# A change to a kernel

A Trainium2 kernel in Tile. Each change is traced through the code before it is run; then its result is given, and at the end why.

## The inputs

From the reference program:

~~~python
D_MODEL = 1024
BATCH = 1
SEQ = 512
DEPTH = 1
HEAD_DIM = 64
HEADS_PER_GROUP = 4
ATTN_PAIRS = ((128, 1), (512, 4), (2048, 16))
N_GROUPS = 3
N_ATTN_HEADS = N_GROUPS * HEADS_PER_GROUP
ATTN_WIDTH = N_ATTN_HEADS * HEAD_DIM
ATTN_OUT_WIDTH = HEADS_PER_GROUP * HEAD_DIM
ATTN_BLOCK = 128
ALIBI_MAX_EXP = 8.0
CONF_WIDTH = 768
CONF_KERNEL = 31
SC_WIDTH = 768
SC_KERNEL = 3
N_BRANCHES = 3
D_FF = 2816
FFN_KERNEL = 3
NORM_EPS = 1e-6
IN_WIDTHS = (ATTN_WIDTH, ATTN_WIDTH, ATTN_WIDTH, CONF_WIDTH, CONF_WIDTH, SC_WIDTH, SC_WIDTH, SC_WIDTH, N_BRANCHES * D_MODEL)
IN_WIDTH = 3 * ATTN_WIDTH + 2 * CONF_WIDTH + 3 * SC_WIDTH + N_BRANCHES * D_MODEL
kernel_name = 'hybrid_dilated_attn_conformer_shortconv_block'
_first_inputs = setup_inputs
_narrow_inputs = setup_inputs
~~~

The reference program's inputs, by name, type and shape:

~~~text
x: float32 [1, 512, 1024]
norm1_g: float32 [1, 1024]
w_in: float32 [1, 1024, 9216]
conf_dw_w: float32 [1, 31, 768]
conf_dw_b: float32 [1, 768]
conf_ln_g: float32 [1, 768]
conf_ln_b: float32 [1, 768]
w_conf_out: float32 [1, 768, 1024]
sc_dw_w: float32 [1, 3, 768]
w_sc_out: float32 [1, 768, 1024]
w_attn_out: float32 [1, 256, 1024]
w_o: float32 [1, 1024, 1024]
norm2_g: float32 [1, 1024]
w_up: float32 [1, 1024, 5632]
ffn_dw_w: float32 [1, 3, 5632]
w_down: float32 [1, 2816, 1024]
final_g: float32 [1024]
~~~

## The kernel

This version passes the check below.

~~~python
from collections import deque
from contextlib import ExitStack
import numpy as np
import concourse.bass as bass
import concourse.tile as tile
from concourse import mybir
from concourse._compat import with_exitstack
F32 = mybir.dt.float32
F32R = mybir.dt.float32r
AF = mybir.ActivationFunctionType
ALU = mybir.AluOpType
AX = mybir.AxisListType
P = 128
D = 1024
S = 512
KD = D // P
HEADS = 4
HD = 64
CONF = 768
KC = CONF // P
CONF_K = 31
DFF = 2816
KF = DFF // P
EPS = 1e-6
NEG = -1e30
N_HEADS_ALL = 12
UNIT = 8
N_UNITS = 1280
WARM = 10
GAP = 1
BUSY, FREE = 1.9, 3.0
G1, G2 = 0, 8
CW = 16
CB = CW + KC * CONF_K
LG = CB + KC
LB = LG + KC
SW = LB + KC
FW = SW + KC * 3
NPAR = FW + 2 * KF * 3
BRANCHES = (("w_sc_out", 2, KC), ("w_attn_out", 0, 2), ("w_conf_out", 1, KC))
def weight_units():
    aw = CONF // P
    a0, g0 = 18, 18 + aw
    b0, c0, x0 = 30, 36, 42
    gate0 = 48
    u = []
    for j in range(KC):
        for k in range(KD):
            u += [("w_in", k, a0 + j), ("w_in", k, g0 + j)]
    for g in range(3):
        for m in (0, 6):
            for p in range(2):
                u += [("w_in", k, m + 2 * g + p) for k in range(KD)]
        if g == 0:
            for k in range(KD):
                u += [("w_in", k, 12 + p) for p in range(2)]
    for k in range(KD):
        u += [("w_in", k, 14 + p) for p in range(4)]
    for j in range(KC):
        for m in (c0, x0, b0):
            u += [("w_in", k, m + j) for k in range(KD)]
    for name, br, n in BRANCHES:
        for s in range(KD + 1):
            if s < KD:
                u += [("w_in", k, gate0 + br * KD + s) for k in range(KD)]
            if s >= 1:
                u += [(name, k, s - 1) for k in range(n)]
    for j in range(KD):
        u += [("w_o", k, j) for k in range(KD)]
    for j in range(KF):
        for m in (j, KF + j):
            u += [("w_up", k, m) for k in range(KD)]
    for k in range(KF):
        u += [("w_down", k, c) for c in range(KD)]
    assert len(u) == N_UNITS
    return u
def score_bias():
    slopes = np.exp2(-8.0 * np.arange(1, N_HEADS_ALL + 1, dtype=np.float32) / np.float32(N_HEADS_ALL)).astype(np.float32)
    i = np.arange(P)
    out = np.zeros((4, P, 512), np.float32)
    q, k = i[:, None], np.arange(256)[None, :]
    steps = q + P - k
    ok = (steps >= 0) & (steps <= 128)
    for p in range(2):
        for h in range(2):
            b = np.where(ok, -(slopes[2 * p + h] * steps.astype(np.float32)), np.float32(NEG))
            out[p, :, h * 256 : (h + 1) * 256] = b
    s1 = i[:, None] - i[None, :]
    s2 = s1 // 4
    ok1 = (s1 >= 0) & (s1 <= 128)
    ok2 = (s1 >= 0) & (s2 <= 128) & (s1 % 4 == 0)
    for p in range(2):
        for h in range(2):
            b1 = np.where(ok1, -(slopes[4 + 2 * p + h] * (s1 * 4).astype(np.float32)), np.float32(NEG))
            b2 = np.where(ok2, -(slopes[8 + 2 * p + h] * (s2 * 16).astype(np.float32)), np.float32(NEG))
            out[2 + p, :, h * 256 : h * 256 + 128] = b1
            out[2 + p, :, h * 256 + 128 : (h + 1) * 256] = b2
    return out
def selector():
    s = np.zeros((4, 256), np.float32)
    for h in range(4):
        s[h, (h // 2) * 128 + (h % 2) * 64 : (h // 2) * 128 + (h % 2) * 64 + 64] = 1.0
    return s
@with_exitstack
def trunk(ctx: ExitStack, tc: tile.TileContext, xT, wts, par, bias, sel, ident, fg, out):
    nc = tc.nc
    cp = ctx.enter_context(tc.tile_pool(name="cp", bufs=1))
    wp = ctx.enter_context(tc.tile_pool(name="wp", bufs=3))
    tp = ctx.enter_context(tc.tile_pool(name="tp", bufs=62))
    sp = ctx.enter_context(tc.tile_pool(name="sp", bufs=2))
    pp = ctx.enter_context(tc.tile_pool(name="pp", bufs=8, space=bass.MemoryType.PSUM))
    V, A, T = nc.vector, nc.scalar, nc.tensor
    def t512(dt=F32, name="t", w=512):
        return tp.tile([P, w], dt, tag="t", name=name)
    def ps512(name="ps"):
        return pp.tile([P, 512], F32, tag="ps", name=name)
    chunks = {}
    def prep(c, pieces=1, load=True, work=True):
        n = UNIT * P // pieces
        cut = [slice(i * n, (i + 1) * n) for i in range(pieces)]
        if load:
            w32 = wp.tile([P, UNIT * P], F32, tag="w32", name=f"w32_{c}", bufs=4)
            hi = wp.tile([P, UNIT * P], F32R, tag="whi", name=f"whi_{c}", bufs=WB)
            lo = wp.tile([P, UNIT * P], F32R, tag="wlo", name=f"wlo_{c}", bufs=WB)
            for s in cut:
                nc.sync.dma_start(w32[:, s], wts[c][:, s])
            chunks[c] = (hi, lo)
            w32s[c] = w32
        if work:
            hi, lo = chunks[c]
            for s in cut:
                w_split(c, s)
    w32s = {}
    def w_split(c, s):
        hi, lo = (q[:, s] for q in chunks[c])
        A.copy(hi, w32s[c][:, s])
        V.tensor_tensor(out=lo, in0=w32s[c][:, s], in1=hi.bitcast(F32), op=ALU.subtract)
    WB = 4
    AHEAD = 2
    state = {"unit": 0, "prepped": 0}
    def take(n=1):
        u = state["unit"]
        c, o = divmod(u, UNIT)
        assert o + n <= UNIT
        while state["prepped"] <= min(c + AHEAD, N_UNITS // UNIT - 1):
            prep(state["prepped"])
            state["prepped"] += 1
        state["unit"] += n
        hi, lo = chunks[c]
        return hi[:, o * P : (o + n) * P], lo[:, o * P : (o + n) * P]
    def mm3(ps, w, x, first, last):
        T.matmul(ps, w[0], x[0], start=first, stop=False)
        T.matmul(ps, w[0], x[1], start=False, stop=False)
        T.matmul(ps, w[1], x[0], start=False, stop=last)
    ones32 = cp.tile([P, P], F32, name="ones32")
    V.memset(ones32, 1.0)
    ones = cp.tile([P, P], F32R, name="ones")
    A.copy(ones, ones32)
    zero = t512(F32R, "zero")
    V.memset(zero.bitcast(F32), 0.0)
    warm = ps512("warm")
    for _ in range(WARM):
        T.matmul(warm, zero[:, :P], zero, start=True, stop=True)
    par_sb = cp.tile([P, NPAR], F32, name="par_sb")
    def pc(i):
        return par_sb[:, i : i + 1]
    xts = [t512(name=f"xT{k}") for k in range(KD)]
    def load_x(k, eng=nc.sync):
        eng.dma_start(xts[k], xT[k])
    prep(0, 2, work=False)
    load_x(0, nc.scalar)
    nc.scalar.dma_start(par_sb, par)
    load_x(1)
    load_x(2)
    load_x(3)
    prep(1, 1, work=False)
    for k in range(4, KD):
        load_x(k)
    state["prepped"] = 2
    ident_sb = cp.tile([P, P], F32, name="ident_sb")
    nc.sync.dma_start(ident_sb, ident)
    sel32 = cp.tile([4, 256], F32, name="sel32")
    nc.sync.dma_start(sel32, sel)
    sel_sb = cp.tile([4, 256], F32R, name="sel_sb")
    def split(src, name, hi_scale=None):
        hi = t512(F32R, name + "h")
        lo = t512(F32R, name + "l")
        if hi_scale is None:
            A.copy(hi, src)
            V.tensor_tensor(out=lo, in0=src, in1=hi.bitcast(F32), op=ALU.subtract)
        else:
            A.activation(hi, src, AF.Copy, scale=hi_scale)
            V.scalar_tensor_tensor(out=lo, in0=src, scalar=hi_scale, in1=hi.bitcast(F32), op0=ALU.mult, op1=ALU.subtract)
        return hi, lo
    def tt(out, a, b, op):
        V.tensor_tensor(out=out, in0=a, in1=b, op=op)
    def sumup(parts, name):
        acc = t512(name=name + "acc")
        tt(acc, parts[0], parts[1], ALU.add)
        for q in parts[2:]:
            tt(acc, acc, q, ALU.add)
        return split(acc, name + "s")
    def colsum(hi, lo, name):
        ps = ps512(name + "ps")
        T.matmul(ps, ones, hi, start=True, stop=False)
        T.matmul(ps, ones, lo, start=False, stop=True)
        return ps
    def rsqrt_of(ps, n, name):
        a = t512(name=name + "a")
        V.tensor_scalar(out=a, in0=ps, scalar1=1.0 / n, scalar2=EPS, op0=ALU.mult, op1=ALU.add)
        y = t512(name=name + "y")
        A.activation(y, a, AF.Sqrt)
        r = t512(name=name + "r")
        V.reciprocal(out=r, in_=y)
        A.activation(y, r, AF.Square)
        V.scalar_tensor_tensor(out=y, in0=y, scalar=-0.5, in1=a, op0=ALU.mult, op1=ALU.mult)
        V.scalar_tensor_tensor(out=r, in0=y, scalar=1.5, in1=r, op0=ALU.add, op1=ALU.mult)
        return r
    class Queue:
        def __init__(self):
            self.q = deque()
        def add(self, fn, cost=0.7):
            self.q.append((cost, fn))
        credit = 0.0
        def run(self, budget):
            self.credit += budget
            while self.q and self.credit > 0:
                cost, fn = self.q.popleft()
                fn()
                self.credit -= cost
        def drain(self):
            self.run(1e9)
    due = {}
    now = [0]
    starts = deque()
    def later(n, fn):
        due.setdefault(now[0] + n, []).append(fn)
    def slot():
        now[0] += 1
        for fn in due.pop(now[0], ()):
            fn()
        if starts:
            starts.popleft()()
        conv.run(BUSY if due else FREE)
    xg = []
    for k in range(KD):
        w_split(k // 4, slice(k % 4 * 256, (k % 4 + 1) * 256))
        xg.append(split(xts[k], f"xg{k}", pc(G1 + k)))
    A.copy(sel_sb, sel32)
    box = {}
    def squares():
        sq = []
        for k in range(KD):
            q = t512(name=f"sq{k}")
            A.activation(q, xts[k], AF.Square)
            sq.append(q)
        return sumup(sq, "n1")
    def hn_of(k):
        def fn():
            y = t512(name=f"hy{k}")
            V.scalar_tensor_tensor(out=y, in0=xts[k], scalar=pc(G1 + k), in1=box["r1"], op0=ALU.mult, op1=ALU.mult)
            hn[k] = split(y, f"hn{k}")
        return fn
    hn = [None] * KD
    conv = Queue()
    apad = []
    cacc = [None] * KC
    def conf_in(j):
        pa, pg = ps512(f"pa{j}"), ps512(f"pg{j}")
        for k in range(KD):
            wa, wg = take(), take()
            mm3(pa, wa, xg[k], k == 0, k == KD - 1)
            mm3(pg, wg, xg[k], k == 0, k == KD - 1)
        return pa, pg
    def conf_gate(j, pa, pg):
        r1 = box["r1"]
        g = t512(name=f"cg{j}")
        tt(g, pg, r1, ALU.mult)
        A.activation(g, g, AF.Sigmoid)
        a = t512(name=f"ca{j}", w=512 + CONF_K - 1)
        V.memset(a[:, : CONF_K - 1], 0.0)
        av = a[:, CONF_K - 1 :]
        tt(av, pa, r1, ALU.mult)
        tt(av, av, g, ALU.mult)
        apad.append(a)
    def conv_tasks(j):
        def first():
            cacc[j] = t512(name=f"cc{j}")
            V.tensor_scalar(out=cacc[j], in0=apad[j][:, 0:512], scalar1=pc(CW + j * CONF_K), scalar2=pc(CB + j), op0=ALU.mult, op1=ALU.add)
        def tap(t):
            return lambda: V.scalar_tensor_tensor(
                out=cacc[j], in0=apad[j][:, t : t + 512], scalar=pc(CW + j * CONF_K + t), in1=cacc[j], op0=ALU.mult, op1=ALU.add
            )
        return [first] + [tap(t) for t in range(1, CONF_K)]
    conf = [None] * KC
    def ln_tasks():
        def mean_sum():
            parts = sumup(cacc, "lm")
            later(2, lambda: mean(parts))
        def mean(parts):
            ps = colsum(*parts, "lm")
            box["mu"] = t512(name="mu")
            A.activation(box["mu"], ps, AF.Copy, scale=1.0 / CONF)
            for i in range(3):
                later(1 + i, lambda i=i: centre(i))
        def centre(i):
            for j in (2 * i, 2 * i + 1):
                tt(cacc[j], cacc[j], box["mu"], ALU.subtract)
                q = t512(name=f"lq{j}")
                A.activation(q, cacc[j], AF.Square)
                box[f"lq{j}"] = q
            if i == 2:
                later(1, var_sum)
        def var_sum():
            parts = sumup([box[f"lq{j}"] for j in range(KC)], "lv")
            later(2, lambda: var(parts))
        def var(parts):
            box["lr"] = rsqrt_of(colsum(*parts, "lv"), CONF, "lv")
            for i in range(3):
                later(1 + i, lambda i=i: done(i))
        def done(i):
            for j in (2 * i, 2 * i + 1):
                tt(cacc[j], cacc[j], box["lr"], ALU.mult)
                y = t512(name=f"cy{j}")
                A.activation(y, cacc[j], AF.Silu, scale=pc(LG + j), bias=pc(LB + j))
                conf[j] = split(y, f"cf{j}")
        conv.add(mean_sum, 5)
    def perm(ap):
        return ap.rearrange("p (i c) -> p c i", c=4)
    def qk_tile(name, permuted):
        ps = ps512(name)
        for k in range(KD):
            mm3(ps, take(), hn[k], k == 0, k == KD - 1)
        hi, lo = t512(F32R, name + "h"), t512(F32R, name + "l")
        if permuted:
            v4 = lambda t: t.rearrange("p (c i) -> p c i", c=4)
            A.copy(v4(hi), perm(ps))
            tt(v4(lo), perm(ps), v4(hi.bitcast(F32)), ALU.subtract)
        else:
            A.copy(hi, ps)
            tt(lo, ps, hi.bitcast(F32), ALU.subtract)
        return hi, lo
    vt = {}
    U = {}
    stats = {}
    def v_tiles(s, n):
        w = []
        for k in range(KD):
            w.append(take(n // P))
        for t in range(4):
            ps = ps512(f"pv{s}{t}")
            for k in range(KD):
                if s == 0:
                    xh, xl = (q[:, t * P : (t + 1) * P] for q in hn[k])
                else:
                    xh, xl = (perm(q)[:, t] for q in hn[k])
                wh, wl = w[k]
                T.matmul(ps[:, :n], xh, wh, start=k == 0, stop=False)
                T.matmul(ps[:, :n], xl, wh, start=False, stop=False)
                T.matmul(ps[:, :n], xh, wl, start=False, stop=k == KD - 1)
            hi, lo = t512(F32R, f"v{s}{t}h"), t512(F32R, f"v{s}{t}l")
            A.copy(hi[:, :n], ps[:, :n])
            tt(lo[:, :n], ps[:, :n], hi[:, :n].bitcast(F32), ALU.subtract)
            vt[s, t] = (hi, lo)
            if s or t % 2:
                slot()
    def block(s, t, p, qk, nm, l):
        n = 128 if (s == 0 and t == 0) else 256
        sc = t512(name=f"sc{s}{t}{p}")
        scv = sc[:, : 2 * n].rearrange("p (h k) -> p h k", h=2)
        bv = bias_sb[2 * s + p].rearrange("p (h k) -> p h k", h=2)[:, :, 256 - n :]
        for h in range(2):
            ps = ps512(f"psc{s}{t}{p}{h}")
            rows = slice(h * HD, (h + 1) * HD)
            qs = slice(t * P, (t + 1) * P)
            ks = slice(max(t - 1, 0) * P, (t + 1) * P) if s == 0 else qs
            for i, (q, k) in enumerate(qk):
                o = ps[:, :n] if s == 0 else ps[:, i * P : (i + 1) * P]
                qh, ql = q[p][0][rows, qs], q[p][1][rows, qs]
                kh, kl = k[p][0][rows, ks], k[p][1][rows, ks]
                T.matmul(o, qh, kh, start=True, stop=False)
                T.matmul(o, qh, kl, start=False, stop=False)
                T.matmul(o, ql, kh, start=False, stop=True)
            V.scalar_tensor_tensor(out=scv[:, h], in0=ps[:, :n], scalar=HD**-0.5, in1=bv[:, h], op0=ALU.mult, op1=ALU.add)
        c0 = t * 4 + p * 2
        V.tensor_reduce(out=nm[:, c0 : c0 + 2], in_=scv, op=ALU.max, axis=AX.X, negate=True)
        for h in range(2):
            A.activation(scv[:, h], scv[:, h], AF.Exp, bias=nm[:, c0 + h : c0 + h + 1], accum_out=l[:, c0 + h : c0 + h + 1])
        later(GAP, lambda: block_t(s, t, p, n, sc, scv))
    def block_t(s, t, p, n, sc, scv):
        pt = ps512(f"pt{s}{t}{p}")
        nb = n // P
        for h in range(2):
            for b in range(nb):
                T.transpose(pt[:, (b * 2 + h) * P : (b * 2 + h + 1) * P], scv[:, h, b * P : (b + 1) * P], ident_sb)
        w = nb * 256
        hi, lo = t512(F32R, f"pth{s}{t}{p}"), t512(F32R, f"ptl{s}{t}{p}")
        A.copy(hi[:, :w], pt[:, :w])
        tt(lo[:, :w], pt[:, :w], hi[:, :w].bitcast(F32), ALU.subtract)
        later(1, lambda: block_v(s, t, p, nb, hi, lo))
    def block_v(s, t, p, nb, hi, lo):
        po = ps512(f"po{s}{t}{p}")
        for b in range(nb):
            if s == 0:
                vv, co = vt[0, max(t - 1, 0) + b], p * P
            else:
                vv, co = vt[1, t], b * 256 + p * P
            vh, vl = (q[:, co : co + P] for q in vv)
            bs = slice(b * 256, (b + 1) * 256)
            T.matmul(po[:, :256], vh, hi[:, bs], start=b == 0, stop=False)
            T.matmul(po[:, :256], vh, lo[:, bs], start=False, stop=False)
            T.matmul(po[:, :256], vl, hi[:, bs], start=False, stop=b == nb - 1)
        for h in range(2):
            rows = slice(h * HD, (h + 1) * HD)
            if s == 0:
                A.copy(U[s, p][rows, t * P : (t + 1) * P], po[rows, h * P : (h + 1) * P])
            else:
                A.copy(perm(U[s, p][rows])[:, t], po[rows, h * P : (h + 1) * P])
        if (s, t, p) == (1, 3, 1):
            later(1, combine_rows)
    def attn_tasks(s, qk):
        nm = sp.tile([P, 16], F32, tag=f"nm{s}", name=f"nm{s}")
        l = sp.tile([P, 16], F32, tag=f"l{s}", name=f"l{s}")
        stats[s] = (nm, l)
        for p in range(2):
            U[s, p] = t512(name=f"U{s}{p}")
        for t in range(4):
            for p in range(2):
                starts.append(lambda t=t, p=p: block(s, t, p, qk, nm, l))
    oT = [None, None]
    def combine_rows():
        rows = {}
        for i, nm in enumerate(("m", "l")):
            for s in range(2):
                ps = ps512(f"st{nm}{s}")
                for t in range(4):
                    T.transpose(ps[0:4, t * P : (t + 1) * P], stats[s][i][:, t * 4 : (t + 1) * 4], ident_sb)
                r = t512(name=f"row{nm}{s}")[0:4]
                if s == 0:
                    A.copy(r, ps[0:4])
                else:
                    A.copy(perm(r), ps[0:4].rearrange("p (c i) -> p c i", c=4))
                rows[nm, s] = r
        mn = t512(name="mn")[0:4]
        tt(mn, rows["m", 0], rows["m", 1], ALU.min)
        e = {}
        den = t512(name="den")[0:4]
        for s in range(2):
            d = rows["m", s]
            tt(d, mn, d, ALU.subtract)
            A.activation(d, d, AF.Exp)
            e[s] = d
            tt(rows["l", s], rows["l", s], d, ALU.mult)
        tt(den, rows["l", 0], rows["l", 1], ALU.add)
        V.reciprocal(out=den, in_=den)
        f = {}
        for s in range(2):
            tt(e[s], e[s], den, ALU.mult)
            hi, lo = t512(F32R, f"fh{s}")[0:4], t512(F32R, f"fl{s}")[0:4]
            A.copy(hi, e[s])
            tt(lo, e[s], hi.bitcast(F32), ALU.subtract)
            f[s] = (hi, lo)
        for p in range(2):
            later(3 + p, lambda p=p: combine_out(f, p))
    def combine_out(f, p):
        if True:
            for s in range(2):
                ps = ps512(f"F{s}{p}")
                T.matmul(ps, sel_sb[:, p * P : (p + 1) * P], f[s][0], start=True, stop=False)
                T.matmul(ps, sel_sb[:, p * P : (p + 1) * P], f[s][1], start=False, stop=True)
                tt(U[s, p], ps, U[s, p], ALU.mult)
            tt(U[0, p], U[0, p], U[1, p], ALU.add)
            oT[p] = split(U[0, p], f"oT{p}")
    short = [None] * KC
    def sc_in(j):
        pt = []
        for n in "cxb":
            ps = ps512(f"p{n}{j}")
            for k in range(KD):
                mm3(ps, take(), hn[k], k == 0, k == KD - 1)
            slot()
            pt.append(ps)
            if n == "c":
                c = t512(name=f"sc_c{j}")
                A.copy(c, ps)
            elif n == "x":
                tt(c, ps, c, ALU.mult)
                y = t512(name=f"sc_y{j}")
                A.activation(y, c, AF.Copy, scale=pc(SW + 3 * j + 2))
                for t in (1, 0):
                    d = 2 - t
                    V.scalar_tensor_tensor(
                        out=y[:, d:], in0=c[:, : 512 - d], scalar=pc(SW + 3 * j + t), in1=y[:, d:], op0=ALU.mult, op1=ALU.add
                    )
            else:
                tt(y, ps, y, ALU.mult)
                short[j] = split(y, f"sh{j}")
    got = {}
    for j in range(KC):
        got[j] = conf_in(j)
        if j == 0:
            parts = squares()
            continue
        if j == 1:
            box["r1"] = rsqrt_of(colsum(*parts, "n1"), D, "n1")
        for i in (0, 1) if j == 1 else (j,):
            conf_gate(i, *got[i])
        if j < 5:
            for k in (2 * j - 2, 2 * j - 1):
                hn_of(k)()
        if j % 2 == 1:
            for a, b in zip(conv_tasks(j - 1), conv_tasks(j)):
                conv.add(a)
                conv.add(b)
        conv.run(2.1)
    ln_tasks()
    bias_sb = []
    for i in range(4):
        t = t512(name=f"bias{i}")
        nc.sync.dma_start(t, bias[i])
        bias_sb.append(t)
    def qk_pair(g):
        out = []
        for m in "qk":
            o = []
            for p in range(2):
                o.append(qk_tile(f"{m}{g}{p}", g > 0))
                slot()
            out.append(o)
        return out
    qk0 = qk_pair(0)
    v_tiles(0, 256)
    attn_tasks(0, [qk0])
    qk12 = [qk_pair(1), qk_pair(2)]
    v_tiles(1, 512)
    attn_tasks(1, qk12)
    for j in range(KC):
        sc_in(j)
    mixed = [None] * KD
    def gate(j, br):
        ps = ps512(f"gt{j}{br}")
        for k in range(KD):
            mm3(ps, take(), hn[k], k == 0, k == KD - 1)
        g = t512(name=f"sg{j}{br}")
        A.activation(g, ps, AF.Sigmoid)
        return g
    def merge(j, br, g):
        ps = ps512(f"mo{j}{br}")
        x = {0: oT, 1: conf, 2: short}[br]
        for k in range(len(x)):
            mm3(ps, take(), x[k], k == 0, k == len(x) - 1)
        tt(g, ps, g, ALU.mult)
        if mixed[j] is None:
            mixed[j] = g
        else:
            tt(mixed[j], mixed[j], g, ALU.add)
        if br == BRANCHES[-1][1]:
            mixed[j] = split(mixed[j], f"mx{j}")
    for _, br, n in BRANCHES:
        if br == 0:
            assert oT[1] is not None
        if br == 1:
            assert conf[-1] is not None
        for s in range(KD + 1):
            if s < KD:
                g = gate(s, br)
                slot()
            if s >= 1:
                merge(s - 1, br, before)
                if n > 2:
                    slot()
            before = g
    assert not due
    xr = []
    for k in range(KD):
        t = t512(name=f"xr{k}")
        nc.sync.dma_start(t, xT[k])
        xr.append(t)
    xg2 = []
    sq2 = []
    x1 = []
    for j in range(KD):
        ps = ps512(f"wo{j}")
        for k in range(KD):
            mm3(ps, take(), mixed[k], k == 0, k == KD - 1)
        tt(xr[j], ps, xr[j], ALU.add)
        x1.append(xr[j])
        xg2.append(split(xr[j], f"xh{j}", pc(G2 + j)))
        q = t512(name=f"s2{j}")
        A.activation(q, xr[j], AF.Square)
        sq2.append(q)
        if j == 1:
            acc2 = t512(name="acc2")
            tt(acc2, sq2[0], sq2[1], ALU.add)
        elif j > 1:
            tt(acc2, acc2, q, ALU.add)
    h2 = [None] * KD
    x1t = [[None, None] for _ in range(4)]
    n2s = split(acc2, "n2s")
    def norm2():
        hi, lo = n2s
        ps = ps512("n2ps")
        T.matmul(ps, ones, hi, start=True, stop=False)
        T.matmul(ps, ones, lo, start=False, stop=True)
        box["r2"] = rsqrt_of(ps, D, "n2")
    def h2_of(k):
        y = t512(name=f"h2y{k}")
        V.scalar_tensor_tensor(out=y, in0=x1[k], scalar=pc(G2 + k), in1=box["r2"], op0=ALU.mult, op1=ALU.mult)
        h2[k] = split(y, f"h2{k}")
    def x1_rows(t, hf):
        ps = ps512(f"xt{t}{hf}")
        for i in range(4):
            T.transpose(ps[:, i * P : (i + 1) * P], x1[hf * 4 + i][:, t * P : (t + 1) * P], ident_sb)
        o = t512(name=f"x1t{t}{hf}")
        A.copy(o, ps)
        x1t[t][hf] = o
    RAW = 3
    ff = [None] * KF
    def up_mm(j, m, x):
        ps = ps512(f"up{m}{j}")
        for k in range(KD):
            mm3(ps, take(), x[k], k == 0, k == KD - 1)
        return ps
    def up_conv(j, m, ps, raw):
        w = FW + 3 * (m * KF + j)
        c = t512(name=f"uc{m}{j}")
        if raw:
            u = t512(name=f"uu{m}{j}")
            tt(u, ps, box["r2"], ALU.mult)
            ps = u
        A.activation(c, ps, AF.Copy, scale=pc(w + 2))
        for t in (1, 0):
            d = 2 - t
            V.scalar_tensor_tensor(out=c[:, d:], in0=ps[:, : 512 - d], scalar=pc(w + t), in1=c[:, d:], op0=ALU.mult, op1=ALU.add)
        return c
    KEEP = 3
    def f_split(k, hf):
        hi = t512(F32R, f"fh{k}{hf}")
        s = slice(hf * 256, (hf + 1) * 256)
        A.copy(hi[:, :256], ff[k][:, s])
        lo = hi[:, 256:]
        tt(lo, ff[k][:, s], hi[:, :256].bitcast(F32), ALU.subtract)
        return hi[:, :256], lo
    order = list(range(KF - 1, KF - 1 - KEEP, -1)) + list(range(KF - KEEP))
    use = [(k, 0) for k in range(KF)] + [(k, 1) for k in order]
    parts = {}
    def f_parts(n):
        for i in range(len(parts), min(n + 3, len(use))):
            parts[i] = f_split(*use[i])
        return parts[n]
    for j in range(KF):
        raw = j < RAW
        pss = []
        for m in range(2):
            pss.append(up_mm(j, m, xg2 if raw else h2))
            if j == m == 0:
                norm2()
        cs = [up_conv(j, m, pss[m], raw) for m in range(2)]
        A.activation(cs[0], cs[0], AF.Silu)
        f = t512(name=f"ff{j}")
        tt(f, cs[0], cs[1], ALU.mult)
        ff[j] = f
        if j == KF - 2:
            f_parts(0)
        if j < RAW:
            for k in range(j * KD // RAW, (j + 1) * KD // RAW):
                h2_of(k)
        elif j < RAW + 8:
            x1_rows((j - RAW) // 2, (j - RAW) % 2)
    fg_sb = [t512(name=f"fg{h}") for h in range(2)]
    for h in range(2):
        nc.sync.dma_start(fg_sb[h], fg[:, h * 512 : (h + 1) * 512].broadcast_to([P, 512]))
    base = state["unit"] // UNIT
    state["unit"] = None
    def wd(k):
        c = base + k
        while state["prepped"] <= min(c + AHEAD, N_UNITS // UNIT - 1):
            prep(state["prepped"])
            state["prepped"] += 1
        return chunks[c]
    def down(ps, f, w, t, first, last, pieces, which):
        fh, fl = (q[:, t * P : (t + 1) * P] for q in f)
        for i in which:
            h, a, n = pieces[i]
            wh, wl = (q[:, h * 512 + a : h * 512 + a + n] for q in w)
            o = ps[i][:, :n]
            T.matmul(o, fh, wh, start=first, stop=False)
            T.matmul(o, fl, wh, start=False, stop=False)
            T.matmul(o, fh, wl, start=False, stop=last)
    def rows_of(t, sums):
        a = sp.tile([P, 1], F32, tag="fa", name=f"fa{t}")
        r = sp.tile([P, 1], F32, tag="fr", name=f"fr{t}")
        z = sp.tile([P, 1], F32, tag="fz", name=f"fz{t}")
        tt(a, sums[0], sums[1], ALU.add)
        for q in sums[2:]:
            tt(a, a, q, ALU.add)
        V.tensor_scalar(out=a, in0=a, scalar1=1.0 / D, scalar2=EPS, op0=ALU.mult, op1=ALU.add)
        A.activation(z, a, AF.Sqrt)
        V.reciprocal(out=r, in_=z)
        tt(z, r, r, ALU.mult)
        V.scalar_tensor_tensor(out=z, in0=z, scalar=-0.5, in1=a, op0=ALU.mult, op1=ALU.mult)
        V.scalar_tensor_tensor(out=r, in0=z, scalar=1.5, in1=r, op0=ALU.add, op1=ALU.mult)
        return r
    HALVES = ((0, 0, 512), (1, 0, 512))
    THIRDS = ((0, 0, 512), (1, 0, 256), (1, 256, 256))
    def residual(t, n, ps, piece):
        h, a, w = piece
        q = x1t[t][h][:, a : a + w]
        tt(q, ps[n][:, :w], q, ALU.add)
        ss = sp.tile([P, 1], F32, tag=f"ss{n}", name=f"ss{t}{n}")
        junk = t512(name=f"jk{t}{n}")
        A.activation(junk[:, :w], q, AF.Square, accum_out=ss)
        return ss
    def finish(t, sums, pieces):
        h = pieces[0][0]
        tt(x1t[t][h], x1t[t][h], fg_sb[h], ALU.mult)
        r = rows_of(t, sums)
        for n, (h, a, w) in enumerate(pieces):
            q, g = x1t[t][h][:, a : a + w], fg_sb[h][:, a : a + w]
            if n == 0:
                A.activation(q, q, AF.Copy, scale=r)
            else:
                V.scalar_tensor_tensor(out=q, in0=q, scalar=r, in1=g, op0=ALU.mult, op1=ALU.mult)
            c = h * 512 + a
            nc.sync.dma_start(out[t * P : (t + 1) * P, c : c + w], q)
    acc = [[ps512(f"dn{t}{h}") for h in range(2)] for t in range(2)]
    for k in range(KF):
        f, w = f_parts(k), wd(k)
        for t in range(2):
            down(acc[t], f, w, t, k == 0, k == KF - 1, HALVES, range(2))
    for t in range(2):
        finish(t, [residual(t, n, acc[t], x) for n, x in enumerate(HALVES)], HALVES)
    acc = [[ps512(f"dn{2 + t}{h}") for h in range(2 + t)] for t in range(2)]
    def again(i):
        if i < KF and i not in done:
            done.add(i)
            prep(base + order[i])
    done = set(range(KEEP))
    tail = []
    for i, k in enumerate(order):
        for n in range(i, i + AHEAD + 1):
            again(n)
        f, w = f_parts(KF + i), chunks[base + k]
        if i < KF - KEEP:
            for t in range(2):
                pieces = THIRDS if t else HALVES
                down(acc[t], f, w, t, i == 0, False, pieces, range(len(pieces)))
        else:
            tail.append((f, w))
    for t in range(2):
        sums = []
        pieces = THIRDS if t else HALVES
        for n, x in enumerate(pieces):
            for i, (f, w) in enumerate(tail):
                down(acc[t], f, w, t, False, i == KEEP - 1, pieces, (n,))
            sums.append(residual(2 + t, n, acc[t], x))
        finish(2 + t, sums, pieces)
def pack_weights(a):
    mats = {n: a[n][0] for n in ("w_in", "w_conf_out", "w_sc_out", "w_attn_out", "w_o", "w_up", "w_down")}
    units = weight_units()
    out = np.empty((N_UNITS // UNIT, P, UNIT, P), np.float32)
    for i, (m, k, c) in enumerate(units):
        out[i // UNIT, :, i % UNIT, :] = mats[m][k * P : (k + 1) * P, c * P : (c + 1) * P]
    return out.reshape(N_UNITS // UNIT, P, UNIT * P)
def pack_params(a):
    def rows(v):
        return np.asarray(v).reshape(-1, P).T
    def taps(w):
        k, c = w.shape
        return np.transpose(w.reshape(k, c // P, P), (2, 1, 0)).reshape(P, -1)
    cols = [
        rows(a["norm1_g"][0]),
        rows(a["norm2_g"][0]),
        taps(a["conf_dw_w"][0]),
        rows(a["conf_dw_b"][0]),
        rows(a["conf_ln_g"][0]),
        rows(a["conf_ln_b"][0]),
        taps(a["sc_dw_w"][0]),
        taps(a["ffn_dw_w"][0]),
    ]
    return np.ascontiguousarray(np.concatenate(cols, axis=1))
def kernel(**inputs):
    import concourse.bacc as bacc
    from concourse.bass_utils import run_bass_kernel_spmd
    a = {k: np.asarray(v) for k, v in inputs.items()}
    arrays = {
        "xT": np.ascontiguousarray(a["x"][0].T).reshape(KD, P, S),
        "wts": pack_weights(a),
        "par": pack_params(a),
        "bias": score_bias(),
        "sel": selector(),
        "ident": np.eye(P, dtype=np.float32),
        "fg": np.ascontiguousarray(a["final_g"]).reshape(1, D),
    }
    nc = bacc.Bacc("TRN2", target_bir_lowering=False, num_devices=1)
    args = [nc.dram_tensor(n, v.shape, F32, kind="ExternalInput").ap() for n, v in arrays.items()]
    out = nc.dram_tensor("out", (S, D), F32, kind="ExternalOutput").ap()
    with tile.TileContext(nc) as tc:
        trunk(tc, *args, out)
    r = run_bass_kernel_spmd(nc, [arrays], core_ids=[0])
    return r.results[0]["out"].reshape(1, S, D)
~~~

## The check

Each version is built for the chip and then run in the instruction-level simulator with its race detector on. The run must end, and the outputs must be finite and agree with the reference within bounds. A version can fail by a data race, a semaphore race, a deadlock, NaN or inf, wrong values, a read of memory that it has not written, or a refusal by the build. The simulator fills memory that was never written with NaN and refuses most reads of bytes that still belong to an earlier tile. Tile gives a tile its slot at its first write; tiles of one tag take their slots in the order in which the code first writes them, while other ready work may be reordered; a deadlock over slots is found when the kernel is built.

## Change 1, to the kernel above

~~~diff
--- before.py
+++ after.py
@@ -27,6 +27,7 @@
 UNIT = 8
 N_UNITS = 1280
 WARM = 10
+EVERY = 1
 GAP = 1
 BUSY, FREE = 1.9, 3.0
 G1, G2 = 0, 8
@@ -131,10 +132,11 @@
             for s in cut:
                 w_split(c, s)
     w32s = {}
+    anchor = [None]
     def w_split(c, s):
         hi, lo = (q[:, s] for q in chunks[c])
         A.copy(hi, w32s[c][:, s])
-        V.tensor_tensor(out=lo, in0=w32s[c][:, s], in1=hi.bitcast(F32), op=ALU.subtract)
+        anchor[0] = V.tensor_tensor(out=lo, in0=w32s[c][:, s], in1=hi.bitcast(F32), op=ALU.subtract).ins
     WB = 4
     AHEAD = 2
     state = {"unit": 0, "prepped": 0}
@@ -226,7 +228,8 @@
             self.credit += budget
             while self.q and self.credit > 0:
                 cost, fn = self.q.popleft()
-                fn()
+                with tc.issue_after(anchor[0]):
+                    fn()
                 self.credit -= cost
         def drain(self):
             self.run(1e9)
@@ -239,7 +242,7 @@
         now[0] += 1
         for fn in due.pop(now[0], ()):
             fn()
-        if starts:
+        if starts and now[0] % EVERY == 0:
             starts.popleft()()
         conv.run(BUSY if due else FREE)
     xg = []
@@ -344,26 +347,27 @@
     U = {}
     stats = {}
     def v_tiles(s, n):
-        w = []
+        pss = [ps512(f"pv{s}{t}") for t in range(4)]
         for k in range(KD):
-            w.append(take(n // P))
-        for t in range(4):
-            ps = ps512(f"pv{s}{t}")
-            for k in range(KD):
+            wh, wl = take(n // P)
+            for t in range(4):
                 if s == 0:
                     xh, xl = (q[:, t * P : (t + 1) * P] for q in hn[k])
                 else:
                     xh, xl = (perm(q)[:, t] for q in hn[k])
-                wh, wl = w[k]
-                T.matmul(ps[:, :n], xh, wh, start=k == 0, stop=False)
-                T.matmul(ps[:, :n], xl, wh, start=False, stop=False)
-                T.matmul(ps[:, :n], xh, wl, start=False, stop=k == KD - 1)
+                o = pss[t][:, :n]
+                T.matmul(o, xh, wh, start=k == 0, stop=False)
+                T.matmul(o, xl, wh, start=False, stop=False)
+                T.matmul(o, xh, wl, start=False, stop=k == KD - 1)
+            if k % (2 if s else 4) == 1 and k < KD - 1:
+                slot()
+        for t in range(4):
+            ps = pss[t]
             hi, lo = t512(F32R, f"v{s}{t}h"), t512(F32R, f"v{s}{t}l")
             A.copy(hi[:, :n], ps[:, :n])
             tt(lo[:, :n], ps[:, :n], hi[:, :n].bitcast(F32), ALU.subtract)
             vt[s, t] = (hi, lo)
-            if s or t % 2:
-                slot()
+        slot()
     def block(s, t, p, qk, nm, l):
         n = 128 if (s == 0 and t == 0) else 256
         sc = t512(name=f"sc{s}{t}{p}")
~~~

### Trace

1. The hunks, in order.
   - `EVERY = 1`: a new module constant.
   - `anchor = [None]`, and `w_split` stores `.ins` of its VectorE subtract. It writes the same `wlo` bytes as before.
   - `Queue.run` wraps `fn()` in `tc.issue_after(anchor[0])`. This touches the order of conv and layer-norm work on VectorE.
   - `slot` adds the condition `now[0] % EVERY == 0`.
   - `v_tiles` moves the k loop outside the t loop and holds four `pv` tiles of PSUM tag `ps` (8 slots). It takes weights k by k, calls `slot()` inside the loop, evacuates at the end, then calls `slot()` once more.

2. `EVERY`: any integer modulo 1 is 0, so `starts.popleft()()` runs whenever `starts` is non-empty, as before. The name is a module global defined before `trunk` runs. This closes.

3. Can `anchor[0]` be None when `run` first uses it?
   - The early calls `prep(0, 2, work=False)` and `prep(1, 1, work=False)` split nothing.
   - The `xg` loop then calls `w_split(k // 4, ...)` for k = 0..7, each of which sets the anchor.
   - The first `conv.run(2.1)` comes in the conf loop at j = 1, since j = 0 does `continue`. The anchor is an instruction by then.
   - The edge goes from each VectorE instruction in the block to an instruction already traced on VectorE. It is NoSync, so it only orders the queue. It removes no wait that data dependences create.

4. Can the edge close a cycle through slots?
   - The anchor writes `wlo` of chunk c+2 when `take` reaches chunk c. With `WB = 4`, that slot came from chunk c-2.
   - All readers of chunk c-2 are traced before the anchor, provided weights are consumed as they are taken.
   - The old `v_tiles(1, 512)` took all four chunks before any matmul. The new one does `wh, wl = take(n // P)` and uses the result at once.
   - For s = 1, take(4) spans 2 k per chunk. At k = 4 the chunk is c0+2 and the prep reaches c0+4, which needs c0's slot. The matmuls of c0 (k = 0, 1) are already traced and need no evacuation, because their PSUM tiles stay open.
   - A conv instruction behind the anchor therefore waits only on earlier work. In the conf loop, `conf_gate` has read `pa`/`pg` before `conv.run`, so those matmuls do not depend on conv tasks either. This closes.

5. Unit order and alignment.
   - The units before `v_tiles(0)` are 6·16 = 96 for conf plus 4·8 = 32 for q and k, which is 128, a multiple of 8.
   - For s = 0, take(2) gives o = 0, 2, 4, 6. For s = 1, take(4) gives o = 0, 4. `assert o + n <= UNIT` holds.
   - Could a callback in `slot()` consume a weight between takes? `block`, `block_t`, `block_v`, the conv taps and the layer-norm tasks never call `take`, so the order by k still matches `weight_units`.

6. PSUM.
   - `pss` creates four tiles, and at k = 0 they are written t = 0, 1, 2, 3 with no other `ps` tile between, since the first `slot()` comes after k = 1. First-write order therefore matches the code.
   - Four slots remain for callbacks. At the first inner slot of `v_tiles(1)`, the last s = 0 block's `block_t` writes one `pt`. At the second, `block_v` writes one `po`. Each is evacuated without needing a `pv` tile, so four slots suffice.
   - Would interleaved accumulation groups clear each other's written bits? The Trainium skill's PSUM page says `first_mm` clears the whole 2 KiB bank on the quadrants written. Each `pv` tile has its own bank, with `start` only at k = 0 and `stop` at k = 7, so no other group's start lands there.
   - The three products per k are unchanged, and for each tile k still runs 0..7 in order, so the sums match the old ones.

7. Slot counts.
   - s = 0: `k % 4 == 1` and k < 7 gives k = 1, 5, plus the final call, so 3 against the old 2.
   - s = 1: `k % 2 == 1` gives k = 1, 3, 5, plus the final call, so 4 as before.
   - The eight s = 0 starts are queued after `v_tiles(0)` and run in the eight slots of `qk_pair(1)` and `qk_pair(2)`.
   - `block_v` for the last one reads `vt[0, 2]` and `vt[0, 3]`, set long before. The s = 1 blocks start after `attn_tasks(1, qk12)`, which follows every `vt[1, t]` assignment.

8. Do `assert conf[-1] is not None` and `assert not due` still hold?
   - The conv queue gets one extra slot of `FREE = 3.0` in `v_tiles(0)`, where `due` is empty. Every later slot has the same `due` state as before, until the layer-norm chain starts.
   - The conv queue therefore empties no later than in the passing version, and its chain of 11 slots ends no later. The attention chain sees the same slots after `attn_tasks(1)`: `combine_rows` at slot 11 and `combine_out` at 14 and 15. Both asserts close.

9. Tag `t` with 62 slots, at the first inner slot of `v_tiles(1)`.
   - The live tiles are `hn` 16, bias 4, `qk12` 16, `vt[0]` at most 8, `U` 2, conv 8, and about 5 for `sc` and the `pth`/`ptl` tiles. That makes 59.
   - Conv stays at 8 at any progress: `apad` 6 + `cacc` 2, then 4 + 4, then 2 + 6. The extra slot does not raise it.
   - The old code already held `vt[1, 0]` here, while the new one allocates the v tiles only after `block_v` is traced. At the end the sum is 16 + 4 + 16 + 8 + 8 + 2 = 54. No slot deadlock follows.

10. Evacuation and operands.
    - `A.copy(hi[:, :n], ps[:, :n])` and the subtract read the same columns that the matmuls wrote: 256 for s = 0, all 512 for s = 1. The unread columns of `hi`/`lo` at s = 0 stay unread, since `co` reaches at most 128 + 128.
    - ScalarE and VectorE reading one bank is ordered by Tile, as is the PE-to-reader order. No operand changes engine or memory.

11. Weighing. No fault was found. The riskiest new access is the four open `pv` banks while `slot()` writes `pt` and `po`. It closes on the eight-slot `ps` pool and on `o = pss[t][:, :n]` giving each group its own bank. The anchor edge points only backwards, and the anchor's slot wait is met by earlier work, as `take` is now followed at once by its matmuls. A small doubt remains over the builder's handling of `.ins`, which no printed line settles. The forecast is a pass.

Verdict before the run: it passes the check (chance of passing: 92 in 100).

### Result

The version passed the check.

## Why change 1 passed

A near version deadlocked:

~~~text
DeadlockException: Deadlock detected!
Tile whi_30_1528 (needed by I-1531, InstTensorCopy from kernel.py::137) is waiting for a slot of tag 'whi' of pool 'wp' (bufs=4); all of that tag's slots are held by whi_26_1377, whi_27_1446, whi_28_1516, whi_29_1522.
If the tiles on a line above must be live at the same time, raise bufs= for their tag or give some of them another tag.
  line 801, in kernel: with tile.TileContext(nc, linearize=True) as tc:
~~~

From that version to this one (the hunks that bear on the fault; 4 others are left out):

~~~diff
--- before.py
+++ after.py
@@ -348,24 +348,25 @@
     stats = {}
     def v_tiles(s, n):
-        w = []
+        pss = [ps512(f"pv{s}{t}") for t in range(4)]
         for k in range(KD):
-            w.append(take(n // P))
-        for t in range(4):
-            ps = ps512(f"pv{s}{t}")
-            for k in range(KD):
+            wh, wl = take(n // P)
+            for t in range(4):
                 if s == 0:
                     xh, xl = (q[:, t * P : (t + 1) * P] for q in hn[k])
                 else:
                     xh, xl = (perm(q)[:, t] for q in hn[k])
-                wh, wl = w[k]
-                T.matmul(ps[:, :n], xh, wh, start=k == 0, stop=False)
-                T.matmul(ps[:, :n], xl, wh, start=False, stop=False)
-                T.matmul(ps[:, :n], xh, wl, start=False, stop=k == KD - 1)
+                o = pss[t][:, :n]
+                T.matmul(o, xh, wh, start=k == 0, stop=False)
+                T.matmul(o, xl, wh, start=False, stop=False)
+                T.matmul(o, xh, wl, start=False, stop=k == KD - 1)
+            if k % (2 if s else 4) == 1 and k < KD - 1:
+                slot()
+        for t in range(4):
+            ps = pss[t]
             hi, lo = t512(F32R, f"v{s}{t}h"), t512(F32R, f"v{s}{t}l")
             A.copy(hi[:, :n], ps[:, :n])
             tt(lo[:, :n], ps[:, :n], hi[:, :n].bitcast(F32), ALU.subtract)
             vt[s, t] = (hi, lo)
-            if s or t % 2:
-                slot()
+        slot()
     def block(s, t, p, qk, nm, l):
         n = 128 if (s == 0 and t == 0) else 256
@@ -799,5 +800,5 @@
     args = [nc.dram_tensor(n, v.shape, F32, kind="ExternalInput").ap() for n, v in arrays.items()]
     out = nc.dram_tensor("out", (S, D), F32, kind="ExternalOutput").ap()
-    with tile.TileContext(nc, linearize=True) as tc:
+    with tile.TileContext(nc) as tc:
         trunk(tc, *args, out)
     r = run_bass_kernel_spmd(nc, [arrays], core_ids=[0])
~~~

It could most easily have broken in the four `whi` slots. Before `v_tiles(1, 512)` the units taken are 96 + 32 + 16 + 64 = 208, so it starts at chunk 26 and covers chunks 26 to 29.

The near version's `w.append(take(n // P))` took everything before any matmul. At k = 4 it enters chunk 28, and `AHEAD = 2` prepares chunk 30. Its `A.copy(hi, w32s[c][:, s])`, likely the blamed copy, needs chunk 26's slot. The readers of chunk 26 are traced later, and `linearize=True` holds them behind. The message names exactly this: `whi_30` waits while `whi_26` to `whi_29` hold all four slots.

Now `wh, wl = take(n // P)` is followed at once by its matmuls for all four t. Chunk 26's readers (k = 0, 1) are therefore traced before chunk 30 is prepared, and the `issue_after` edge points to an anchor whose slot wait is met by earlier work.

The old loop passed in the kernel before the change, without `linearize=True`, because the matmuls could then be scheduled ahead of the waiting copy. The near version differs in both `v_tiles` and `linearize`, and no run shown has the new `v_tiles` with `linearize=True`. The rule comes from the code's counts and the message.

On a chip. No chip run of this version is shown, and a pass in the simulator leaves that open.

The trace in hindsight. The forecast was right. Step 4 decided it: at k = 4 the prep reaches c0+4 and needs c0's slot, whose readers are already traced; here c0 = 26, as in the message.

Step 6 is false in "the last s = 0 block's `block_t` writes one `pt`" as the count for that slot: the seventh block's `block_v` also falls due there, so a `pt` and a `po` are written. With four `pv` tiles that is six of eight slots, and the conclusion stands.

The sums 128, 59 and 54, the 11 slots and the 11, 14 and 15 recount correctly. Step 11 ranks the PSUM banks as riskiest; the near run points to the weight slots. Its doubt over `.ins` is settled by the pass.

To carry over. When a change adds ordering edges or linearizes a kernel that prefetches into a small ring, check at each prefetch that every reader of the slot being reused has already been traced, counting chunks held by a loop that collects operands before using them.
